# A change to a kernel

A Trainium2 kernel in Tile for eight cores. Each change is traced through the code before it is run; then its result is given, and at the end why.

## The inputs

From the reference program:

~~~python
D_MODEL = 1024
BATCH = 1
SEQ = 2048
DEPTH = 1
D_MIX = D_MODEL
D_GLA = D_MIX // 2
D_CONV = D_MIX - D_GLA
GLA_HEADS = 4
GLA_DV = D_GLA // GLA_HEADS
GLA_DK = GLA_DV // 2
GLA_DQK = GLA_HEADS * GLA_DK
GLA_LOWRANK = 16
GATE_NORMALIZER = 16.0
CHUNK = 64
CONF_KERNEL = 31
CONF_GROUPS = 4
FFN_HIDDEN = 2816
FFN_KERNEL = 3
N_MOD = 6
EPS = 1e-6
SPLITS = (GLA_DQK, 2 * GLA_DQK, 2 * GLA_DQK + D_GLA, 2 * GLA_DQK + 2 * D_GLA,
          2 * GLA_DQK + 2 * D_GLA + GLA_LOWRANK)
IN_COLS = 2 * GLA_DQK + 2 * D_GLA + GLA_LOWRANK + 2 * D_CONV
kernel_name = "hymba_gla_conformer_convffn_adaln"
_drawn_inputs = setup_float32
def setup_float32(seed: int = 0) -> dict:
    key = jax.random.key(0)
    ks = jax.random.split(key, 22)
    def nrm(k, shape, scale):
        return jax.random.normal(k, shape, jnp.float32) * scale
    F2 = 2 * FFN_HIDDEN
    return {
        "x": nrm(ks[0], (BATCH, SEQ, D_MODEL), 1.0),
        "c": nrm(ks[1], (BATCH, D_MODEL), 1.0),
        "ada_w": nrm(ks[2], (DEPTH, D_MODEL, N_MOD * D_MODEL), D_MODEL ** -0.5),
        "ada_b": nrm(ks[3], (DEPTH, N_MOD * D_MODEL), 0.02),
        "norm1_g": 1.0 + nrm(ks[4], (DEPTH, D_MODEL), 0.02),
        "w_in": nrm(ks[5], (DEPTH, D_MODEL, IN_COLS), D_MODEL ** -0.5),
        "w_alpha": nrm(ks[6], (DEPTH, GLA_LOWRANK, GLA_DQK), GLA_LOWRANK ** -0.5),
        "b_alpha": nrm(ks[7], (DEPTH, GLA_DQK), 0.1),
        "gla_norm_g": 1.0 + nrm(ks[8], (DEPTH, GLA_DV), 0.02),
        "conf_dw_w": nrm(ks[9], (DEPTH, CONF_KERNEL, D_CONV), CONF_KERNEL ** -0.5),
        "conf_dw_b": nrm(ks[10], (DEPTH, D_CONV), 0.02),
        "conf_gn_g": 1.0 + nrm(ks[11], (DEPTH, D_CONV), 0.02),
        "conf_gn_b": nrm(ks[12], (DEPTH, D_CONV), 0.02),
        "conf_pw_w": nrm(ks[13], (DEPTH, D_CONV, D_CONV), D_CONV ** -0.5),
        "conf_pw_b": nrm(ks[14], (DEPTH, D_CONV), 0.02),
        "w_out": nrm(ks[15], (DEPTH, D_MIX, D_MODEL), D_MIX ** -0.5),
        "norm2_g": 1.0 + nrm(ks[16], (DEPTH, D_MODEL), 0.02),
        "w_up": nrm(ks[17], (DEPTH, D_MODEL, F2), D_MODEL ** -0.5),
        "ffn_dw_w": nrm(ks[18], (DEPTH, FFN_KERNEL, F2), FFN_KERNEL ** -0.5),
        "ffn_dw_b": nrm(ks[19], (DEPTH, F2), 0.02),
        "w_down": nrm(ks[20], (DEPTH, FFN_HIDDEN, D_MODEL), FFN_HIDDEN ** -0.5),
        "final_g": 1.0 + nrm(ks[21], (D_MODEL,), 0.02),
    }
def setup_float32(seed=0):
    import zlib
    import numpy as np
    out = dict(_drawn_inputs(seed))
    spreads = {}
    factors = {'norm1_g': 3.88,
     'gla_norm_g': 7.395,
     'conf_dw_b': 27.143,
     'conf_gn_g': 64.0,
     'conf_gn_b': 64.0,
     'conf_pw_b': 57.264,
     'norm2_g': 13.232,
     'ffn_dw_b': 14.087,
     'final_g': 7.694}
    for name, (base, spread) in spreads.items():
        noise = np.random.default_rng([zlib.crc32(name.encode()), seed]).standard_normal(out[name].shape)
        drawn = base * np.exp(spread * noise) if base else spread * noise
        out[name] = __import__('jax').numpy.asarray(drawn.astype(out[name].dtype))
    for name, factor in factors.items():
        out[name] = (out[name] * factor).astype(out[name].dtype)
    return out
def setup_inputs():
    return {k: jnp.asarray(v).astype(jnp.bfloat16) for k, v in setup_float32(0).items()}
~~~

## The kernel

This version passes the check below. Parts that the changes do not touch are left out, as marked.

~~~python
import concourse.bass as bass
from concourse import mybir
from concourse.kernels.custom_comms.operand import get_peer_info
from concourse.libnrt import ArmIdentity
from concourse.masks import make_identity
BF = mybir.dt.bfloat16
F32 = mybir.dt.float32
AF = mybir.ActivationFunctionType
OP = mybir.AluOpType
P = 128
EPS = 1e-6
NT = 288
HALO = 32
GROUPS = [list(range(8))]
def input_shard_spec():
    return {}
def kernel(tc, ins, outs):
    nc = tc.nc
    out = outs[0]
    x = ins["x"][0]
    V, A, G, T, S = nc.vector, nc.scalar, nc.gpsimd, nc.tensor, nc.sync
    pid = nc.partition_id()
    from contextlib import ExitStack
    where = {a.logical: a.pa for a in (ArmIdentity(k, n=128) for k in range(128))}
    ET = mybir.EngineType
    with ExitStack() as es:
        wp = es.enter_context(tc.sbuf_pool(name="wp", bufs=1))
        lp = es.enter_context(tc.sbuf_pool(name="lp", bufs=1))
        ps = es.enter_context(tc.psum_pool(name="ps", bufs=6))
        mid = tc.sbuf_pool(name="mid", bufs=1)
        mp = mid.__enter__()
        es.enter_context(tc.manual_schedule(engines={ET.PE, ET.Activation, ET.SP, ET.DVE, ET.Pool}))
        def bank(name, shape=None, dtype=F32):
            return ps.tile(shape or [P, 512], dtype, tag="bank", name=name)
        def abank(name, shape=None, dtype=F32):
            return ps.tile(shape or [P, 512], dtype, tag="abank", bufs=2, name=name)
        ev1 = lp.tile([P, 8, 2], F32, name="ev1")
        ev2 = lp.tile([P, 8, 4], F32, name="ev2")
        ev3 = mp.tile([P, 8, 260], BF, name="ev3")
        ev4 = lp.tile([P, 8, 16], BF, name="ev4")
        kp_ = lambda v: v.rearrange("(k p) -> k p", p=P)
        R1 = lp.tile([24, P], BF, name="R1")
        w_in = ins["w_in"][0].rearrange("(k p) f -> p k f", p=P)
        ada = ins["ada_w"][0].rearrange("(k p) f -> p k f", p=P)
        ada1 = wp.tile([P, 8, 256], BF, tag="wup", bufs=6, name="ada1")
        xo = mp.tile([P, 2, 1024], BF, tag="a4", name="xo")
        xh = mp.tile([HALO, 1024], BF, name="xh")
        wal = lp.tile([P, 8, 16], BF, name="wal")
        walpha = lp.tile([16, 256], BF, name="walpha")
        A.dma_start(out=R1[0:8, :], in_=kp_(ins["c"][0]))
        A.preload_act_table_set("silu_and_others")
        A.dma_start(out=R1[8:16, :], in_=kp_(ins["norm1_g"][0]))
        A.dma_start(out=R1[22:24, :], in_=kp_(ins["b_alpha"][0]))
        S.dma_start(out=xo[:, 0, :], in_=x[bass.ds(pid * 256, P), :])
        S.dma_start(out=ada1[:], in_=ada[:, :, bass.ds(pid * 256, 256)])
        S.dma_start(out=xo[:, 1, :], in_=x[bass.ds(pid * 256 + P, P), :])
        hrow = ((pid + 7) % 8) * 256 + 224
        S.dma_start(out=xh[:], in_=x[bass.ds(hrow, HALO), :])
        S.dma_start(out=R1[16:18, :], in_=kp_(ins["ada_b"][0, bass.ds(pid * 256, 256)]))
        S.dma_start(out=R1[18:22, :], in_=kp_(ins["ada_b"][0, bass.ds(pid * 512 + 2048, 512)]))
        S.dma_start(out=wal[:], in_=w_in[:, :, 1536:1552])
        S.dma_start(out=walpha[:], in_=ins["w_alpha"][0])
        wqk = wp.tile([P, 8, 512], BF, tag="t0", name="wqk")
        R2 = lp.tile([113, P], BF, name="R2")
        small = []
        r0 = 0
# ... lines 67 to 72 left out
        R3 = lp.tile([88, P], BF, name="R3")
        small.append((R3[:], fdw[0:2].rearrange("t k p -> (t k) p")))
        Q = lp.tile([P, 4, 32], BF, name="Q")
# ... lines 76 to 80 left out
        def smalls(n):
            for _ in range(min(n, len(small))):
                d, sr = small.pop()
                S.dma_start(out=d, in_=sr)
# ... lines 85 to 87 left out
        wv = wp.tile([P, 8, 512], BF, tag="t1", name="wv")
# ... lines 89 to 91 left out
        for j in range(2):
            t = wp.tile([P, 8, 2, 256], BF, tag=f"t{2 + j}", name=f"wu{j}")
# ... lines 94 to 96 left out
        ada2 = wp.tile([P, 8, 512], BF, tag="wup", bufs=6, name="ada2")
        for j in range(2):
            queue.append((ada2[:, :, 256 * j:256 * j + 256], ada[:, :, bass.ds(pid * 512 + 2048 + 256 * j, 256)]))
        wg = wp.tile([P, 8, 512], BF, tag="t4", name="wg")
        for j in range(2):
            queue.append((wg[:, :, 256 * j:256 * j + 256], w_in[:, :, 1024 + 256 * j:1280 + 256 * j]))
        wpw = wp.tile([P, 4, 512], BF, tag="t5", name="wpw")
        queue.append((wpw[:], ins["conf_pw_w"][0].rearrange("(k p) f -> p k f", p=P)))
        wo = wp.tile([P, 8, 1024], BF, tag="wo", name="wo")
# ... lines 106 to 111 left out
        def need_up(j):
            t = wp.tile([P, 8, 2, 256], BF, tag="wup", bufs=6, name=f"wup{j}")
            queue.append((t[:, :, 0, :], wusrc[:, :, 256 * j:256 * j + 256]))
            queue.append((t[:, :, 1, :], wusrc[:, :, 2816 + 256 * j:2816 + 256 * j + 256]))
            wup.append(t)
        def need_down(j):
            n = 4 if j < 5 else 2
            t = wp.tile([P, n, 1024], BF, tag=f"t{j}", name=f"wd{j}")
            for hf in range(n // 2):
                queue.append((t[:, 2 * hf:2 * hf + 2, :], wdsrc[:, 4 * j + 2 * hf:4 * j + 2 * hf + 2, :]))
            wd.append(t)
        def bulk(n, after=None):
            for _ in range(n):
                dst, src = queue.pop(0)
                ld = S.dma_start(out=dst, in_=src)
                if after is not None:
                    tc.add_manual_dep(ld.ins, after.ins.name, sync, reason="order of loads")
                elif len(issued) >= 3:
                    tc.add_manual_dep(ld.ins, issued[-3].ins.name, sync, reason="order of loads")
                issued.append(ld)
        ident = lp.tile([P, P], BF, name="ident")
        make_identity(nc, ident[:])
        G.memset(Q[:], 0.0)
        warm = lp.tile([P, 256], BF, name="warm")
        V.memset(warm[:], 0.0)
        onesf = lp.tile([P, 256], F32, name="onesf")
        nhalf = lp.tile([P, 3], F32, name="nhalf")
        V.memset(nhalf[:], -0.5)
        ss = mp.tile([P, 3], F32, name="ss")
        V.memset(ss[:], 1.0)
        ones = lp.tile([P, P], BF, name="ones")
        V.memset(ones[:], 1.0 / 128.0)
        epsb = lp.tile([P, 1], F32, name="epsb")
        V.memset(epsb[:], EPS)
        tab = lp.tile([P, 32], F32, name="tab")
# ... lines 147 to 150 left out
        rmask = lp.tile([P, 8], F32, name="rmask")
        V.tensor_copy(rmask[:], tab[:, bass.ds(8 - vpid, 8)])
        onehot = lp.tile([P, 8], F32, name="onehot")
        V.tensor_copy(onehot[:], tab[:, bass.ds(24 - vpid, 8)])
        V.memset(onesf[:], 1.0)
        cent = lp.tile([P, P], BF, name="cent")
        V.tensor_scalar(cent[:], ident[:], -1.0 / 128.0, None, op0=OP.add)
        D4 = lp.tile([P, 32], BF, name="D4")
        for s in range(4):
            V.tensor_copy(D4[32 * s:32 * s + 32, :], ident[32 * s:32 * s + 32, 32 * s:32 * s + 32])
        with tc.collective(replica_groups=GROUPS, shared_outs=[ev1[:], ev2[:], ev3[:], ev4[:]], sems=4) as cc:
            def transpose_rows(R, n, name):
                pt = bank(name + "p", [P, 128], BF)
                T.transpose(pt[:, 0:n], R[0:n, :], ident[0:n, 0:n])
                return pt
            wb = bank("warmp", [P, 256])
            def warmup(n):
                for _ in range(n):
                    T.matmul(wb[:], lhsT=ident[:], rhs=warm[:], start=True, stop=True, skip_group_check=True)
            r0p = transpose_rows(R1, 8, "r0")
            warmup(8)
            cact = lp.tile([P, 8], BF, name="cact")
            A.activation(cact[:], r0p[:, 0:8], AF.Silu)
            junk = mp.tile([P, 1024], BF, tag="sp", name="junk")
            rst = mp.tile([P, 3], F32, name="rst")
            DH = mp.tile([P, 3, P], BF, tag="scT", name="DH")
            xT = lp.tile([P, 8, 256], BF, name="xT")
            def stat(t):
                n = P if t < 2 else HALO
                src = xo[:, t, :] if t < 2 else xh[:]
                A.activation(junk[0:n, :], src, AF.Square, accum_out=ss[0:n, t:t + 1])
            def scale(t):
                n = P if t < 2 else HALO
                c = slice(t, t + 1)
                V.tensor_scalar(rst[0:n, c], ss[0:n, c], 1.0 / 1024.0, EPS, op0=OP.mult, op1=OP.add)
                G.tensor_tensor(rst[0:n, c], rst[0:n, c], nhalf[0:n, c], op=OP.pow)
            def diag(t):
                n = P if t < 2 else HALO
                c = slice(t, t + 1)
                V.tensor_scalar(DH[0:n, t, 0:n], ident[0:n, 0:n], rst[0:n, c], None, op0=OP.mult)
            def raw(t):
                pt = abank("xtp", [P, 8, P], BF)
                for k in range(8):
                    T.transpose(pt[:, k, :], xo[:, t, k * P:(k + 1) * P], ident[:])
                return pt
            pt0 = raw(0)
            stat(0)
            scale(0)
            A.copy(xT[:, 0:4, 0:P], pt0[:, 0:4, :])
            diag(0)
            V.tensor_copy(xT[:, 4:8, 0:P], pt0[:, 4:8, :])
            warmup(2)
            m1p = bank("m1p", [P, 2])
            for j in range(2):
                for k in range(8):
                    T.matmul(m1p[:, j:j + 1], lhsT=ada1[:, k, j * P:(j + 1) * P], rhs=cact[:, k:k + 1],
                             start=(k == 0), stop=(k == 7))
            r1p = transpose_rows(R1, 24, "r1")
            c1 = lp.tile([P, 16], F32, name="c1")
            V.tensor_copy(c1[:], r1p[:, 8:24])
            m1 = lp.tile([P, 2], F32, name="m1")
            m1i = V.tensor_tensor(m1[:], m1p[:], c1[:, 8:10], op=OP.add)
            inc1 = cc.remote_dma_broadcast_einops(ev1[:], m1[:], remote_sem=cc.sems[0], repeat="R p f -> S p R f")
            cc.wait_inc(cc.sems[0], inc1, acquire=[ev1[:]])
            pt1 = raw(1)
            stat(1)
            stat(2)
            scale(1)
            scale(2)
            A.copy(xT[:, 0:4, P:2 * P], pt1[:, 0:4, :])
            diag(1)
            diag(2)
            V.tensor_copy(xT[:, 4:8, P:2 * P], pt1[:, 4:8, :])
            queue.insert(0, (wqk[:, :, 256:512], w_in[:, :, 256:512]))
            bulk(1, after=m1i)
            queue.insert(0, (wqk[:, :, 0:256], w_in[:, :, 0:256]))
            for _ in range(7):
                bulk(1)
                smalls(3)
            smalls(30)
            xns = [(bank if k < 6 else abank)("xnp", [P, NT]) for k in range(8)]
            def xnorm(k, t):
                if t < 2:
                    T.matmul(xns[k][:, HALO + t * P:HALO + (t + 1) * P], lhsT=xo[:, t, k * P:(k + 1) * P],
                             rhs=DH[:, t, :], start=True, stop=True, skip_group_check=True)
                else:
                    T.matmul(xns[k][:, 0:HALO], lhsT=xh[:, k * P:(k + 1) * P], rhs=DH[0:HALO, 2, 0:HALO],
                             start=True, stop=True, skip_group_check=True)
            for k in range(8):
                xnorm(k, 0)
            for _ in range(14):
                T.matmul(xns[5][:, 160:288], lhsT=ident[:], rhs=warm[:, 0:128], start=True, stop=True, skip_group_check=True)
# ... lines 243 to 247 left out
            a1 = lp.tile([P, 8], F32, name="a1")
            V.scalar_tensor_tensor(a1[:], ev1f[:, 8:16], 1.0, c1[:, 0:8], op0=OP.add, op1=OP.mult)
            nbal = lp.tile([P, 2], F32, name="nbal")
            V.tensor_scalar(nbal[:], c1[:, 14:16], -1.0, None, op0=OP.mult)
            hT = mp.tile([P, 8, NT], BF, tag="hT", name="hT")
# ... lines 253 to 258 left out
            cmask = lp.tile([P, P], BF, name="cmask")
# ... lines 260 to 262 left out
            G.memset(cmask[0:64, 64:128], 0.0)
            def proj(pt_ap, w, cols, tok):
                for k in range(8):
                    T.matmul(pt_ap, lhsT=w[:, k, cols], rhs=hT[:, k, tok], start=(k == 0), stop=(k == 7))
            alp = bank("alp", [16, 256])
            proj(alp[:], wal, slice(0, 16), own)
            alr = mp.tile([16, 256], BF, tag="alr", name="alr")
            A.copy(alr[:], alp[:])
            kp = abank("kp", [P, 2, 256])
            qpp = abank("qpp", [P, 2, 256])
            proj(kp[:, 0, :], wqk, slice(256, 384), own)
            lg = bank("lg", [P, 2, 256])
            for j in range(2):
                T.matmul(lg[:, j, :], lhsT=walpha[:, j * P:(j + 1) * P], rhs=alr[:], start=True, stop=True)
            proj(kp[:, 1, :], wqk, slice(384, 512), own)
            for j in range(2):
                proj(qpp[:, j, :], wqk, slice(j * P, (j + 1) * P), own)
            sp = mp.tile([P, 2, 256], F32, tag="sp", name="sp")
            GF = mp.tile([P, 2, 256], F32, name="GF")
            for j in range(2):
                A.activation(sp[:, j, :], lg[:, j, :], AF.Softplus, bias=nbal[:, j:j + 1], scale=-1.0)
                V.tensor_tensor_scan(GF[:, j, :], onesf[:], sp[:, j, :], 0.0, op0=OP.mult, op1=OP.add)
            GF8 = GF[:].rearrange("p j (c t) -> p (j c) t", t=64)
            ref = GF8[:, :, 31:32]
            last = GF8[:, :, 63:64]
            D1 = mp.tile([P, 8, 64], F32, tag="sp", name="D1")
            V.tensor_tensor(D1[:], GF8, ref.to_broadcast([P, 8, 64]), op=OP.subtract)
            sm = mp.tile([P, 4, 8], F32, name="sm")
            prev = mp.tile([P, 2, 4], F32, name="prev")
# ... lines 292 to 300 left out
            snd = mp.tile([P, 260], BF, name="snd")
            G.tensor_copy(snd[:, 256:258].unsqueeze(2), GF[:, :, 255:256])
            G.tensor_tensor(snd[:, 258:260].unsqueeze(2), GF[:, :, 255:256], snd[:, 256:258].unsqueeze(2), op=OP.subtract)
            E1 = mp.tile([P, 512], BF, tag="e0", name="E1")
            E2 = mp.tile([P, 512], BF, tag="e1", name="E2")
            D1f = D1[:].rearrange("p a b -> p (a b)")
            A.activation(E2[:], D1f, AF.Exp, scale=1.0 / 16.0)
            sme = mp.tile([P, 4, 8], F32, name="sme")
            A.activation(sme[:], sm[:], AF.Exp, scale=-1.0 / 16.0)
            A.activation(E1[:], D1f, AF.Exp, scale=-1.0 / 16.0)
            kg = mp.tile([P, 2, 256], BF, name="kg")
            qg = mp.tile([P, 2, 256], BF, name="qg")
            ke = mp.tile([P, 2, 256], BF, name="ke")
            qe = mp.tile([P, 2, 256], BF, name="qe")
            qi = mp.tile([P, 2, 256], BF, name="qi")
# ... lines 316 to 322 left out
            vv = mp.tile([P, 2, 512], BF, name="vv")
            def vproj(t):
                vp = bank("vp")
                for k in range(8):
                    T.matmul(vp[:], lhsT=hT[:, k, HALO + t * P:HALO + (t + 1) * P], rhs=wv[:, k, :],
                             start=(k == 0), stop=(k == 7))
                A.copy(vv[:, t, :], vp[:])
            vproj(0)
            r2p = transpose_rows(R2, 113, "r2")
            c2 = lp.tile([P, 113], F32, name="c2")
            V.tensor_copy(c2[:], r2p[:, 0:113])
            r3p = transpose_rows(R3, 88, "r3")
            c3 = lp.tile([P, 88], F32, name="c3")
# ... lines 336 to 340 left out
            wvv = mp.tile([P, P], BF, name="wvv")
            V.tensor_scalar(wvv[:], qp[:], 0.5, None, op0=OP.mult)
            WC = mp.tile([P, 8, 16, 32], BF, name="WC")
            def build_wc(ct):
                G.tensor_tensor(WC[:, :, 4 * ct:4 * ct + 4, :],
                                D4[:].unsqueeze(1).unsqueeze(1).to_broadcast([P, 8, 4, 32]),
                                wvv[:].rearrange("p (m g) -> p m g", g=16)[:, :, 4 * ct:4 * ct + 4].unsqueeze(3)
                                .to_broadcast([P, 8, 4, 32]), op=OP.mult)
# ... lines 349 to 352 left out
            u = mp.tile([P, 4, 292], BF, name="u")
            G.memset(u[:, :, 288:292], 0.0)
            U4 = mp.tile([P, 16, NT], BF, name="U4")
            ud = tc.dram_tile([512, 292], BF, name="ud")
            def uproj(ct):
                gp = bank("gp", [P, NT])
                vp2 = bank("vp2", [P, NT])
                w = wu[ct // 2]
                cols = slice((ct % 2) * P, (ct % 2 + 1) * P)
                for k in range(8):
                    T.matmul(gp[:], lhsT=w[:, k, 1, cols], rhs=hT[:, k, :], start=(k == 0), stop=(k == 7))
                th = mp.tile([P, NT], BF, tag="th", bufs=2, name="th")
                A.activation(th[:], gp[:], AF.Tanh, scale=0.5)
                for k in range(8):
                    T.matmul(vp2[:], lhsT=w[:, k, 0, cols], rhs=hT[:, k, :], start=(k == 0), stop=(k == 7))
                V.scalar_tensor_tensor(u[:, ct, 0:NT], th[:], 1.0, vp2[:], op0=OP.add, op1=OP.mult)
                V.tensor_scalar(u[:, ct, 0:HALO], u[:, ct, 0:HALO], rmask[:, 0:1], None, op0=OP.mult)
                if ct % 2:
                    c0 = ct - 1
                    S.dma_start(out=ud[c0 * P:(c0 + 2) * P, :].rearrange("(a p) t -> p a t", p=P), in_=u[:, c0:c0 + 2, :])
                    for s in range(4):
                        S.dma_start(out=U4[32 * s:32 * s + 32, 4 * c0:4 * c0 + 8, :],
                                    in_=ud[c0 * P:(c0 + 2) * P, s:s + NT].rearrange("(g c) t -> c g t", c=32))
            uproj(0)
            keT = mp.tile([P, 2, 2, P], BF, name="keT")
# ... lines 378 to 395 left out
            Ls = mp.tile([P, 2, 3, P], F32, name="Ls")
            Lb = mp.tile([P, 2, 3, P], BF, name="Lb")
            for j in range(2):
# ... lines 399 to 402 left out
                V.scalar_tensor_tensor(snd[:, j * P:(j + 1) * P], Ls[:, j, 2, :], dec(3), kv[1][:, j, 1, :],
                                       op0=OP.mult, op1=OP.add)
            inc3 = cc.remote_dma_broadcast_einops(ev3[:], snd[:], remote_sem=cc.sems[2], repeat="R p f -> S p R f")
            cc.wait_inc(cc.sems[2], inc3, acquire=[ev3[:]])
            bulk(2)
            uproj(2)
# ... lines 409 to 416 left out
            m2 = lp.tile([P, 4], F32, name="m2")
            V.tensor_tensor(m2[:], m2p[:], c1[:, 10:14], op=OP.add)
            inc2 = cc.remote_dma_broadcast_einops(ev2[:], m2[:], remote_sem=cc.sems[1], repeat="R p f -> S p R f")
            cc.wait_inc(cc.sems[1], inc2, acquire=[ev2[:]])
            ev2f = ev2[:].rearrange("p r f -> p (r f)")
            gt1, sh2, sc2, gt2 = ev2f[:, 0:8], ev2f[:, 8:16], ev2f[:, 16:24], ev2f[:, 24:32]
            bulk(3)
            scT = mp.tile([P, 2, 2, 2, P], BF, tag="scT", name="scT")
            for par in range(2):
                sc = bank("sc", [P, 2, 2, P])
                rows = slice(64 * par, 64 * par + 64)
                for j in range(2):
                    for t in range(2):
                        T.matmul(sc[:, j, t, :], lhsT=kg[rows, j, t * P:(t + 1) * P],
                                 rhs=qg[rows, j, t * P:(t + 1) * P], start=True, stop=True,
                                 tile_position=(64 * par, 0), skip_group_check=True)
                V.tensor_tensor(scT[:, par].rearrange("p j t i -> p (j t) i"), sc[:].rearrange("p j t i -> p (j t) i"),
                                cmask[:].unsqueeze(1).to_broadcast([P, 4, P]), op=OP.mult)
            sg = mp.tile([P, 2, 2, 256], BF, name="sg")
            gps = {}
            def gate(j, par):
                if par == 0:
                    gps[j] = bank("gp2", [P, 2, 256])
                h = 2 * j + par
                proj(gps[j][:, par, :], wg, slice(h * P, (h + 1) * P), own)
            def gate_act(j):
                tg = mp.tile([P, 512], BF, tag="sqo", bufs=2, name="tg")
                gf = gps[j][:].rearrange("p a b -> p (a b)")
                A.activation(tg[:], gf, AF.Tanh, scale=0.5)
                V.scalar_tensor_tensor(sg[:, j].rearrange("p a b -> p (a b)"), tg[:], 1.0, gf, op0=OP.add, op1=OP.mult)
            gate(0, 0)
            gate(0, 1)
            mg = mp.tile([P, 2, 8], F32, name="mg")
# ... lines 450 to 453 left out
            cum = mp.tile([P, 2, 8], F32, name="cum")
            for j in range(2):
                V.tensor_tensor_scan(cum[:, j, :], onesf[:, 0:8], mg[:, j, :], 0.0, op0=OP.mult, op1=OP.add)
            cf = mp.tile([P, 2, 8], F32, name="cf")
            V.tensor_tensor(cf[:], cum[:], cum[:, :, 7:8].to_broadcast([P, 2, 8]), op=OP.subtract)
            A.activation(cf[:], cf[:], AF.Exp, scale=1.0 / 16.0)
            V.tensor_tensor(cf[:], cf[:], rmask[:].unsqueeze(1).to_broadcast([P, 2, 8]), op=OP.mult)
            Sin = mp.tile([P, 2, P], F32, name="Sin")
            Sb = mp.tile([P, 2, P], BF, name="Sb")
            gate_act(0)
            A.preload_act_table_set("natural_log_exp_and_others")
            oT = [abank("oT0", [P, 2, 256]), abank("oT1", [P, 2, 256])]
            def o_intra():
                for par in range(2):
                    for j in range(2):
                        h = 2 * j + par
                        for t in range(2):
                            T.matmul(oT[par][:, j, t * P:(t + 1) * P], lhsT=vv[:, t, h * P:(h + 1) * P],
                                     rhs=scT[:, par, j, t, :], start=(j == 0 and t == 0), stop=False,
                                     skip_group_check=True)
            def o_local():
                for par in range(2):
                    rows = slice(64 * par, 64 * par + 64)
                    for j in range(2):
                        for c in range(1, 4):
                            T.matmul(oT[par][:, j, 64 * c:64 * c + 64], lhsT=Lb[rows, j, c - 1, :],
                                     rhs=qe[rows, j, 64 * c:64 * c + 64], start=False, stop=False,
                                     tile_position=(64 * par, 0), skip_group_check=True)
            def o_prior():
                for par in range(2):
                    rows = slice(64 * par, 64 * par + 64)
                    for j in range(2):
                        T.matmul(oT[par][:, j, :], lhsT=Sb[rows, j, :], rhs=qi[rows, j, :], start=False, stop=(j == 1),
                                 tile_position=(64 * par, 0), skip_group_check=True)
            u2 = mp.tile([P, 4, 256], BF, name="u2")
            su = mp.tile([P, 4, 256], BF, name="su")
            ce, va, sqs, cns = {}, {}, {}, {}
            def conv(ct):
                cp = bank("cp", [P, 256])
                for m in range(8):
                    for q in range(4):
                        g = 4 * ct + q
                        T.matmul(cp[32 * q:32 * q + 32, :], lhsT=WC[:, m, g, :],
                                 rhs=U4[:, g, 2 + 4 * m:2 + 4 * m + 256], start=(m == 0), stop=(m == 7),
                                 tile_position=(0, 32 * q), skip_group_check=True)
                A.activation(u2[:, ct, :], cp[:], AF.Identity, bias=dwb[:, ct:ct + 1])
            def center(j):
                ce[j] = bank("ce", [P, 2, 256])
                for i in range(2):
                    T.matmul(ce[j][:, i, :], lhsT=cent[:], rhs=u2[:, 2 * j + i, :], start=True, stop=True)
                sqs[j] = mp.tile([P, 512], BF, tag="sq", bufs=2, name="sq")
                A.activation(sqs[j][:], ce[j][:].rearrange("p a b -> p (a b)"), AF.Square)
            lns = {}
            def variance(j):
                va[j] = bank("va")
                T.matmul(va[j][:], lhsT=ones[:], rhs=sqs[j][:], start=True, stop=True)
                lns[j] = mp.tile([P, 512], F32, tag="ln", bufs=2, name="ln")
            def rs_ln(j):
                A.activation(lns[j][:], va[j][:], AF.Ln, bias=epsb[:])
            def rs_exp(j):
                A.activation(lns[j][:], lns[j][:], AF.Exp, scale=-0.5)
                cns[j] = mp.tile([P, 2, 256], BF, tag="cn", bufs=2, name="cn")
                V.tensor_tensor(cns[j][:].rearrange("p a b -> p (a b)"), ce[j][:].rearrange("p a b -> p (a b)"), lns[j][:],
                                op=OP.mult)
            def gnsilu(j):
                for i in range(2):
                    ct = 2 * j + i
                    A.activation(su[:, ct, :], cns[j][:, i, :], AF.Silu, bias=gnb[:, ct:ct + 1], scale=gng[:, ct:ct + 1])
            def combine():
                for r in range(7):
                    for j in range(2):
                        src = ev3[:, r, j * P:(j + 1) * P]
                        if r == 0:
                            V.tensor_scalar(Sin[:, j, :], src, cf[:, j, 0:1], None, op0=OP.mult)
                        else:
                            V.scalar_tensor_tensor((Sb if r == 6 else Sin)[:, j, :], src, cf[:, j, r:r + 1], Sin[:, j, :],
                                                   op0=OP.mult, op1=OP.add)
# ... lines 531 to 551 left out
            for par in range(2):
                sq = mp.tile([P, 512], BF, tag=f"e{par}", name="sqq")
                A.activation(sq[:], oT[par][:].rearrange("p a b -> p (a b)"), AF.Square)
                osq.append(sq)
            gate_act(1)
            A.preload_act_table_set("natural_log_exp_and_others")
            hglag = mp.tile([P, 1], F32, name="hglag")
            V.tensor_scalar(hglag[:], glag, 0.5, None, op0=OP.mult)
            a2 = lp.tile([P, 8], F32, name="a2")
            V.scalar_tensor_tensor(a2[:], sc2, 1.0, n2g, op0=OP.add, op1=OP.mult)
            yT = mp.tile([P, 8, 256], BF, tag="b4", name="yT")
# ... lines 563 to 568 left out
            for par in range(2):
                t = bank("vao")
                T.matmul(t[:], lhsT=ones[:], rhs=osq[par][:], start=True, stop=True)
                vao.append(t)
            for co in range(4):
                src = pps[co // 2][:, co % 2, :]
                if co % 2:
                    A.activation(yT[:, 4 + co, :], src, AF.Identity, bias=pwb[:, co:co + 1])
                else:
                    V.tensor_scalar(yT[:, 4 + co, :], src, pwb[:, co:co + 1], None, op0=OP.add)
            for par in range(2):
                ln = mp.tile([P, 512], F32, tag="ln", bufs=2, name="lno")
                A.activation(ln[:], vao[par][:], AF.Ln, bias=epsb[:])
                A.activation(ln[:], ln[:], AF.Exp, scale=-0.5)
                on = mp.tile([P, 2, 256], BF, tag="cn", bufs=2, name="on")
# ... lines 584 to 592 left out
            x1T = lp.tile([P, 8, 256], BF, name="x1T")
            x1q = mp.tile([P, 8, 256], BF, tag="a4", name="x1q")
            yp = [bank(f"yp{d}", [P, 2, 256]) for d in range(4)]
            msp = bank("msp", [P, 256])
            def yproj(d, ks):
                for k in ks:
                    T.matmul(yp[d // 2][:, d % 2, :], lhsT=wo[:, k, d * P:(d + 1) * P], rhs=yT[:, k, :],
                             start=(d % 2 == 0 and k == 4), stop=(k == 3), skip_group_check=True)
            def mean_square(d):
                T.matmul(msp[:], lhsT=ones[:], rhs=x1q[:, order[d], :], start=(d == 0), stop=(d == 7))
            for d in range(8):
                yproj(d, range(4, 8))
            gt2b = lp.tile([P, 1024], BF, name="gt2b")
            gt2c = mp.tile([P, 8, P], BF, tag="WC", name="gt2c")
            G.tensor_copy(gt2c[:], gt2.unsqueeze(2).to_broadcast([P, 8, P]))
            order = (0, 2, 4, 6, 1, 3, 5, 7)
            for n, d in enumerate(order):
                yproj(d, range(0, 4))
                V.scalar_tensor_tensor(x1T[:, d, :], yp[d // 2][:, d % 2, :], gt1[:, d:d + 1], xT[:, d, :],
                                       op0=OP.mult, op1=OP.add)
                A.activation(x1q[:, d, :], x1T[:, d, :], AF.Square)
                if n >= 2:
                    mean_square(n - 2)
                if n == 3:
                    for hh in range(2):
                        gb = abank("gb")
                        for e in range(4):
                            T.matmul(gb[:, e * P:(e + 1) * P], lhsT=gt2c[:, 4 * hh + e, :], rhs=ident[:], start=True, stop=True)
                        (V.tensor_copy if hh else A.copy)(gt2b[:, hh * 512:(hh + 1) * 512], gb[:])
            xps = [abank("x1p", [P, 1024], BF) for _ in range(2)]
            def x1_transpose(ds):
                for t in range(2):
                    for d in ds:
                        T.transpose(xps[t][:, d * P:(d + 1) * P], x1T[:, d, t * P:(t + 1) * P], ident[:])
# ... lines 627 to 634 left out
            ln2 = mp.tile([P, 256], F32, tag="ln", bufs=2, name="ln2")
            A.activation(ln2[:], msp[:], AF.Ln, bias=epsb[:], scale=0.125)
            rs2 = mp.tile([P, 256], BF, tag="alr", name="rs2")
            A.activation(rs2[:], ln2[:], AF.Exp, scale=-0.5)
            h2T = lp.tile([P, 8, 258], BF, name="h2T")
            hm = mp.tile([P, 8, 256], BF, tag="hT", name="hm")
            hl = lp.tile([P, 8, 2], BF, name="hl")
            for d in range(8):
                V.tensor_tensor(hm[:, d, :], x1T[:, d, :], rs2[:], op=OP.mult)
                if d % 2:
                    A.activation(h2T[:, d, 2:258], hm[:, d, :], AF.Identity, bias=sh2[:, d:d + 1], scale=a2[:, d:d + 1])
                else:
                    V.tensor_scalar(h2T[:, d, 2:258], hm[:, d, :], a2[:, d:d + 1], sh2[:, d:d + 1], op0=OP.mult, op1=OP.add)
            V.tensor_copy(hl[:], h2T[:, :, 256:258])
            inc4 = cc.remote_dma_broadcast_einops(ev4[:], hl[:].rearrange("p a b -> p (a b)"), remote_sem=cc.sems[3],
                                                  repeat="R p f -> S p R f")
            cc.wait_inc(cc.sems[3], inc4, acquire=[ev4[:]])
# ... lines 652 to 660 left out
            hsel = lp.tile([P, 8, 16], F32, name="hsel")
            V.tensor_tensor(hsel[:], ev4[:], onehot[:].unsqueeze(2).to_broadcast([P, 8, 16]), op=OP.mult)
            hsum = lp.tile([P, 16], F32, name="hsum")
# ... lines 664 to 667 left out
        ev5 = [[fp.tile([P, 8, 512], BF, name=f"ev5_{t}{h}") for h in range(2)] for t in range(2)]
        gT = fp.tile([P, 22, 256], BF, name="gT")
        x1k = fp.tile([P, 2, 1024], BF, name="x1k")
        fgb = fp.tile([P, 1024], BF, name="fgb")
        S.dma_start(out=fgb[:], in_=ins["final_g"][:].partition_broadcast(P))
# ... lines 673 to 678 left out
        with tc.collective(replica_groups=GROUPS, shared_outs=[e[:] for p_ in ev5 for e in p_], sems=4) as cc:
# ... lines 680 to 684 left out
            dp = {}
            def down_half(t, hid, hh):
                T.matmul(dp[t][hh][:], lhsT=gT[:, hid, t * P:(t + 1) * P],
                         rhs=wd[hid // 4][:, hid % 4, hh * 512:(hh + 1) * 512],
                         start=(hid == 0), stop=(hid == 21))
            def down(t, hid):
                down_half(t, hid, 0)
                down_half(t, hid, 1)
# ... lines 693 to 700 left out
            def product():
                i, sz, zc = pend.pop(0)
                G.tensor_tensor(gT[:, i, :], sz[:], zc[:], op=OP.mult)
            for i in range(22):
                zs = []
                for gv in range(2):
# ... lines 707 to 715 left out
                    za = fp.tile([P, 256], BF, tag="za", bufs=4, name="za")
                    A.activation(za[:], z[:, 2:258], AF.Identity, bias=fb[:, f:f + 1], scale=fw2[:, f:f + 1])
                    zb = fp.tile([P, 256], BF, tag="zb", bufs=4, name="zb")
                    V.scalar_tensor_tensor(zb[:], z[:, 1:257], fw1[:, f:f + 1], za[:], op0=OP.mult, op1=OP.add)
                    zc = fp.tile([P, 256], BF, tag="zc", bufs=4, name="zc")
                    V.scalar_tensor_tensor(zc[:], z[:, 0:256], fw0[:, f:f + 1], zb[:], op0=OP.mult, op1=OP.add)
                    zs.append(zc)
                sz = fp.tile([P, 256], BF, tag="sz", bufs=3, name="sz")
# ... lines 724 to 738 left out
            def residual(t, hh):
                if hh == 0:
                    x2s[t] = fp.tile([P, 1024], BF, tag="x2", bufs=2, name="x2")
                    s2s[t] = fp.tile([P, 2], F32, tag="s2", bufs=2, name="s2")
                    xgs[t] = fp.tile([P, 1024], BF, tag="xg", bufs=2, name="xg")
                hs = slice(hh * 512, (hh + 1) * 512)
                tm = fp.tile([P, 512], BF, tag="tm", bufs=2, name="tm")
                V.tensor_tensor(tm[:], dp[t][hh][:], gt2b[:, hs], op=OP.mult)
                V.tensor_tensor(x2s[t][:, hs], tm[:], x1k[:, t, hs], op=OP.add)
                jk = fp.tile([P, 512], BF, tag="jk", bufs=2, name="jk")
                A.activation(jk[:], x2s[t][:, hs], AF.Square, accum_out=s2s[t][:, hh:hh + 1])
                V.tensor_tensor(xgs[t][:, hs], x2s[t][:, hs], fgb[:, hs], op=OP.mult)
            def finish(t):
                r = fp.tile([P, 1], F32, tag="r", bufs=2, name="r")
# ... lines 753 to 755 left out
                o = fp.tile([P, 1024], BF, tag="o", bufs=2, name="o")
# ... lines 757 to 759 left out
                for arm in tc.SwitchCoreId([ET.Pool, ET.SP], n=128):
# ... lines 761 to 768 left out
                    else:
                        S.dma_start(out=ov[t][:, 0, :], in_=o[:])
                        if t == 0:
                            cc.wait_entry_barrier(synchronizes=[e[:] for p_ in ev5 for e in p_])
                        inc = sum(bin(get_peer_info(where[arm.logical + q], home).peer_dma_mask).count("1")
                                  for q in range(1, 8))
                        for hh in range(2):
                            cc.wait_inc(cc.sems[2 * t + hh], inc, acquire=[ev5[t][hh][:]])
                            S.dma_start(out=ov[t][:, 1:8, hh * 512:(hh + 1) * 512], in_=ev5[t][hh][:, 1:8, :])
            dp[1] = [bank("d10"), bank("d11")]
# ... lines 779 to 787 left out
~~~

## The check

Each version is built for the chip and then run in the instruction-level simulator with its race detector on. The run must end, and the outputs must be finite and agree with the reference within bounds. A version can fail by a data race, a semaphore race, a deadlock, NaN or inf, wrong values, a read of memory that it has not written, or a refusal by the build. The simulator fills memory that was never written with NaN and refuses most reads of bytes that still belong to an earlier tile. Tile gives a tile its slot at its first write; tiles of one tag take their slots in the order in which the code first writes them, while other ready work may be reordered; a deadlock over slots is found when the kernel is built.

## Change 1, to the kernel above

~~~diff
--- before.py
+++ after.py
@@ -163,14 +163,15 @@
                 pt = bank(name + "p", [P, 128], BF)
                 T.transpose(pt[:, 0:n], R[0:n, :], ident[0:n, 0:n])
                 return pt
-            wb = bank("warmp", [P, 256])
+            rp = bank("rp", [P, 128], BF)
+            wb = bank("wb", [P, 264])
             def warmup(n):
                 for _ in range(n):
-                    T.matmul(wb[:], lhsT=ident[:], rhs=warm[:], start=True, stop=True, skip_group_check=True)
-            r0p = transpose_rows(R1, 8, "r0")
+                    T.matmul(wb[:, 0:256], lhsT=ident[:], rhs=warm[:], start=True, stop=True, skip_group_check=True)
+            T.transpose(rp[:, 64:72], R1[0:8, :], ident[0:8, 0:8])
             warmup(8)
             cact = lp.tile([P, 8], BF, name="cact")
-            A.activation(cact[:], r0p[:, 0:8], AF.Silu)
+            A.activation(cact[:], rp[:, 64:72], AF.Silu)
             junk = mp.tile([P, 1024], BF, tag="sp", name="junk")
             rst = mp.tile([P, 3], F32, name="rst")
             DH = mp.tile([P, 3, P], BF, tag="scT", name="DH")
@@ -199,28 +200,28 @@
             A.copy(xT[:, 0:4, 0:P], pt0[:, 0:4, :])
             diag(0)
             V.tensor_copy(xT[:, 4:8, 0:P], pt0[:, 4:8, :])
-            warmup(2)
-            m1p = bank("m1p", [P, 2])
+            warmup(3)
+            m1p = wb[:, 256:258]
             for j in range(2):
                 for k in range(8):
                     T.matmul(m1p[:, j:j + 1], lhsT=ada1[:, k, j * P:(j + 1) * P], rhs=cact[:, k:k + 1],
-                             start=(k == 0), stop=(k == 7))
-            r1p = transpose_rows(R1, 24, "r1")
+                             start=(k == 0), stop=(k == 7), skip_group_check=True)
+            T.transpose(rp[:, 0:24], R1[0:24, :], ident[0:24, 0:24])
             c1 = lp.tile([P, 16], F32, name="c1")
-            V.tensor_copy(c1[:], r1p[:, 8:24])
+            V.tensor_copy(c1[:], rp[:, 8:24])
             m1 = lp.tile([P, 2], F32, name="m1")
-            m1i = V.tensor_tensor(m1[:], m1p[:], c1[:, 8:10], op=OP.add)
+            m1i = V.tensor_tensor(m1[:], m1p, c1[:, 8:10], op=OP.add)
             inc1 = cc.remote_dma_broadcast_einops(ev1[:], m1[:], remote_sem=cc.sems[0], repeat="R p f -> S p R f")
             cc.wait_inc(cc.sems[0], inc1, acquire=[ev1[:]])
             pt1 = raw(1)
             stat(1)
             stat(2)
             scale(1)
+            V.tensor_copy(xT[:, 0:4, P:2 * P], pt1[:, 0:4, :])
+            V.tensor_copy(xT[:, 4:8, P:2 * P], pt1[:, 4:8, :])
+            diag(1)
             scale(2)
-            A.copy(xT[:, 0:4, P:2 * P], pt1[:, 0:4, :])
-            diag(1)
             diag(2)
-            V.tensor_copy(xT[:, 4:8, P:2 * P], pt1[:, 4:8, :])
             queue.insert(0, (wqk[:, :, 256:512], w_in[:, :, 256:512]))
             bulk(1, after=m1i)
             queue.insert(0, (wqk[:, :, 0:256], w_in[:, :, 0:256]))
@@ -228,7 +229,7 @@
                 bulk(1)
                 smalls(3)
             smalls(30)
-            xns = [(bank if k < 6 else abank)("xnp", [P, NT]) for k in range(8)]
+            xns = [(bank if k > 1 else abank)("xnp", [P, NT]) for k in range(8)]
             def xnorm(k, t):
                 if t < 2:
                     T.matmul(xns[k][:, HALO + t * P:HALO + (t + 1) * P], lhsT=xo[:, t, k * P:(k + 1) * P],
@@ -236,10 +237,10 @@
                 else:
                     T.matmul(xns[k][:, 0:HALO], lhsT=xh[:, k * P:(k + 1) * P], rhs=DH[0:HALO, 2, 0:HALO],
                              start=True, stop=True, skip_group_check=True)
-            for k in range(8):
+            for k in (2, 3, 4, 5, 6, 7, 0, 1):
                 xnorm(k, 0)
-            for _ in range(14):
-                T.matmul(xns[5][:, 160:288], lhsT=ident[:], rhs=warm[:, 0:128], start=True, stop=True, skip_group_check=True)
+            for _ in range(5):
+                T.matmul(xns[2][:, 160:288], lhsT=ident[:], rhs=warm[:, 0:128], start=True, stop=True, skip_group_check=True)
             for k in range(8):
                 xnorm(k, 1)
             for k in range(8):
@@ -264,19 +265,21 @@
             def proj(pt_ap, w, cols, tok):
                 for k in range(8):
                     T.matmul(pt_ap, lhsT=w[:, k, cols], rhs=hT[:, k, tok], start=(k == 0), stop=(k == 7))
-            alp = bank("alp", [16, 256])
-            proj(alp[:], wal, slice(0, 16), own)
+            alp = abank("alp", [16, 256])
+            kp = abank("kp", [P, 2, 256])
+            for k in range(8):
+                T.matmul(alp[:], lhsT=wal[:, k, :], rhs=hT[:, k, own], start=(k == 0), stop=(k == 7))
+                for j in range(2):
+                    T.matmul(kp[:, j, :], lhsT=wqk[:, k, 256 + j * P:384 + j * P], rhs=hT[:, k, own],
+                             start=(k == 0 and j == 0), stop=(k == 7), skip_group_check=True)
             alr = mp.tile([16, 256], BF, tag="alr", name="alr")
             A.copy(alr[:], alp[:])
-            kp = abank("kp", [P, 2, 256])
+            lg = bank("lg", [P, 2, 256])
             qpp = abank("qpp", [P, 2, 256])
-            proj(kp[:, 0, :], wqk, slice(256, 384), own)
-            lg = bank("lg", [P, 2, 256])
+            proj(qpp[:, 0, :], wqk, slice(0, P), own)
             for j in range(2):
                 T.matmul(lg[:, j, :], lhsT=walpha[:, j * P:(j + 1) * P], rhs=alr[:], start=True, stop=True)
-            proj(kp[:, 1, :], wqk, slice(384, 512), own)
-            for j in range(2):
-                proj(qpp[:, j, :], wqk, slice(j * P, (j + 1) * P), own)
+            proj(qpp[:, 1, :], wqk, slice(P, 2 * P), own)
             sp = mp.tile([P, 2, 256], F32, tag="sp", name="sp")
             GF = mp.tile([P, 2, 256], F32, name="GF")
             for j in range(2):
@@ -370,6 +373,7 @@
                 if ct % 2:
                     c0 = ct - 1
                     S.dma_start(out=ud[c0 * P:(c0 + 2) * P, :].rearrange("(a p) t -> p a t", p=P), in_=u[:, c0:c0 + 2, :])
+                    bulk(1)
                     for s in range(4):
                         S.dma_start(out=U4[32 * s:32 * s + 32, 4 * c0:4 * c0 + 8, :],
                                     in_=ud[c0 * P:(c0 + 2) * P, s:s + NT].rearrange("(g c) t -> c g t", c=32))
@@ -404,7 +408,6 @@
                                        op0=OP.mult, op1=OP.add)
             inc3 = cc.remote_dma_broadcast_einops(ev3[:], snd[:], remote_sem=cc.sems[2], repeat="R p f -> S p R f")
             cc.wait_inc(cc.sems[2], inc3, acquire=[ev3[:]])
-            bulk(2)
             uproj(2)
             uproj(3)
             for j in range(2):
@@ -433,7 +436,7 @@
                 V.tensor_tensor(scT[:, par].rearrange("p j t i -> p (j t) i"), sc[:].rearrange("p j t i -> p (j t) i"),
                                 cmask[:].unsqueeze(1).to_broadcast([P, 4, P]), op=OP.mult)
             sg = mp.tile([P, 2, 2, 256], BF, name="sg")
-            gps = {}
+            gps, tgs = {}, {}
             def gate(j, par):
                 if par == 0:
                     gps[j] = bank("gp2", [P, 2, 256])
@@ -443,6 +446,9 @@
                 tg = mp.tile([P, 512], BF, tag="sqo", bufs=2, name="tg")
                 gf = gps[j][:].rearrange("p a b -> p (a b)")
                 A.activation(tg[:], gf, AF.Tanh, scale=0.5)
+                tgs[j] = (tg, gf)
+            def gate_mul(j):
+                tg, gf = tgs[j]
                 V.scalar_tensor_tensor(sg[:, j].rearrange("p a b -> p (a b)"), tg[:], 1.0, gf, op0=OP.add, op1=OP.mult)
             gate(0, 0)
             gate(0, 1)
@@ -461,6 +467,7 @@
             Sin = mp.tile([P, 2, P], F32, name="Sin")
             Sb = mp.tile([P, 2, P], BF, name="Sb")
             gate_act(0)
+            gate_mul(0)
             A.preload_act_table_set("natural_log_exp_and_others")
             oT = [abank("oT0", [P, 2, 256]), abank("oT1", [P, 2, 256])]
             def o_intra():
@@ -551,8 +558,18 @@
             osq = []
             for par in range(2):
                 sq = mp.tile([P, 512], BF, tag=f"e{par}", name="sqq")
-                A.activation(sq[:], oT[par][:].rearrange("p a b -> p (a b)"), AF.Square)
+                of = oT[par][:].rearrange("p a b -> p (a b)")
+                V.tensor_tensor(sq[:], of, of, op=OP.mult)
                 osq.append(sq)
+            gt2b = lp.tile([P, 1024], BF, name="gt2b")
+            gt2c = mp.tile([P, 8, P], BF, tag="WC", name="gt2c")
+            G.tensor_copy(gt2c[:], gt2.unsqueeze(2).to_broadcast([P, 8, P]))
+            gbs = []
+            for hh in range(2):
+                gb = bank("gb")
+                for e in range(4):
+                    T.matmul(gb[:, e * P:(e + 1) * P], lhsT=gt2c[:, 4 * hh + e, :], rhs=ident[:], start=True, stop=True)
+                gbs.append(gb)
             gate_act(1)
             A.preload_act_table_set("natural_log_exp_and_others")
             hglag = mp.tile([P, 1], F32, name="hglag")
@@ -572,10 +589,8 @@
                 vao.append(t)
             for co in range(4):
                 src = pps[co // 2][:, co % 2, :]
-                if co % 2:
-                    A.activation(yT[:, 4 + co, :], src, AF.Identity, bias=pwb[:, co:co + 1])
-                else:
-                    V.tensor_scalar(yT[:, 4 + co, :], src, pwb[:, co:co + 1], None, op0=OP.add)
+                V.tensor_scalar(yT[:, 4 + co, :], src, pwb[:, co:co + 1], None, op0=OP.add)
+            gate_mul(1)
             for par in range(2):
                 ln = mp.tile([P, 512], F32, tag="ln", bufs=2, name="lno")
                 A.activation(ln[:], vao[par][:], AF.Ln, bias=epsb[:])
@@ -600,11 +615,11 @@
                              start=(d % 2 == 0 and k == 4), stop=(k == 3), skip_group_check=True)
             def mean_square(d):
                 T.matmul(msp[:], lhsT=ones[:], rhs=x1q[:, order[d], :], start=(d == 0), stop=(d == 7))
-            for d in range(8):
-                yproj(d, range(4, 8))
-            gt2b = lp.tile([P, 1024], BF, name="gt2b")
-            gt2c = mp.tile([P, 8, P], BF, tag="WC", name="gt2c")
-            G.tensor_copy(gt2c[:], gt2.unsqueeze(2).to_broadcast([P, 8, P]))
+            for k in range(4, 8):
+                for d in range(8):
+                    yproj(d, (k,))
+            for hh in range(2):
+                A.copy(gt2b[:, hh * 512:(hh + 1) * 512], gbs[hh][:])
             order = (0, 2, 4, 6, 1, 3, 5, 7)
             for n, d in enumerate(order):
                 yproj(d, range(0, 4))
@@ -613,12 +628,6 @@
                 A.activation(x1q[:, d, :], x1T[:, d, :], AF.Square)
                 if n >= 2:
                     mean_square(n - 2)
-                if n == 3:
-                    for hh in range(2):
-                        gb = abank("gb")
-                        for e in range(4):
-                            T.matmul(gb[:, e * P:(e + 1) * P], lhsT=gt2c[:, 4 * hh + e, :], rhs=ident[:], start=True, stop=True)
-                        (V.tensor_copy if hh else A.copy)(gt2b[:, hh * 512:(hh + 1) * 512], gb[:])
             xps = [abank("x1p", [P, 1024], BF) for _ in range(2)]
             def x1_transpose(ds):
                 for t in range(2):
@@ -639,16 +648,19 @@
             h2T = lp.tile([P, 8, 258], BF, name="h2T")
             hm = mp.tile([P, 8, 256], BF, tag="hT", name="hm")
             hl = lp.tile([P, 8, 2], BF, name="hl")
+            hlf = lp.tile([P, 8, 2], F32, name="hlf")
+            V.tensor_tensor(hlf[:], x1T[:, :, 254:256], rs2[:, 254:256].unsqueeze(1).to_broadcast([P, 8, 2]), op=OP.mult)
+            V.tensor_tensor(hlf[:], hlf[:], a2[:].unsqueeze(2).to_broadcast([P, 8, 2]), op=OP.mult)
+            V.tensor_tensor(hl[:], hlf[:], sh2.unsqueeze(2).to_broadcast([P, 8, 2]), op=OP.add)
+            inc4 = cc.remote_dma_broadcast_einops(ev4[:], hl[:].rearrange("p a b -> p (a b)"), remote_sem=cc.sems[3],
+                                                  repeat="R p f -> S p R f")
+            cc.wait_inc(cc.sems[3], inc4, acquire=[ev4[:]])
             for d in range(8):
                 V.tensor_tensor(hm[:, d, :], x1T[:, d, :], rs2[:], op=OP.mult)
                 if d % 2:
                     A.activation(h2T[:, d, 2:258], hm[:, d, :], AF.Identity, bias=sh2[:, d:d + 1], scale=a2[:, d:d + 1])
                 else:
                     V.tensor_scalar(h2T[:, d, 2:258], hm[:, d, :], a2[:, d:d + 1], sh2[:, d:d + 1], op0=OP.mult, op1=OP.add)
-            V.tensor_copy(hl[:], h2T[:, :, 256:258])
-            inc4 = cc.remote_dma_broadcast_einops(ev4[:], hl[:].rearrange("p a b -> p (a b)"), remote_sem=cc.sems[3],
-                                                  repeat="R p f -> S p R f")
-            cc.wait_inc(cc.sems[3], inc4, acquire=[ev4[:]])
             A.preload_act_table_set("silu_and_others")
             pre = []
             for n in range(6):
~~~

### Trace

1. The hunks in order.
 - Warm-up: `rp` (128 bf16 columns) and `wb` (264 fp32 columns, 1056 bytes) replace `r0p`, `warmp`, `m1p` and `r1p`; tag "bank".
 - Second x tile: the `xT` copies of `pt1` go to V, and `diag(1)`/`scale(2)` move.
 - `xns`: k = 2..7 in "bank", 0 and 1 in "abank"; 5 dummies into `xns[2]`.
 - `alp`/`kp` are interleaved, `alp` goes to "abank", and `qpp` is split around `lg`.
 - `bulk(2)` becomes `bulk(1)` in `uproj(1)` and `uproj(3)`.
 - `gate_act` is split; `gate_mul(1)` comes later.
 - `sqq`: an A Square becomes a V `tensor_tensor` of `of` with `of`.
 - `gt2c`/`gb` come earlier, with `gb` in "bank"; the copies to `gt2b` are on A after `yproj`.
 - The `yT` bias is all on V; `yproj` runs k outer.
 - `hl` is computed through `hlf`, and broadcast 4 is sent before the `h2T` loop.

2. `rp` and `wb`. Does sharing a bank destroy a value? `T.transpose(rp[:, 64:72], ...)` is read by `A.activation(cact[:], rp[:, 64:72], ...)`; the later transpose writes 0:24, and `c1` reads 8:24. Bits are cleared, not data, and every span is even and word-aligned. Tile orders two engines on one bank of one tensor. In `wb` the warm-ups fill 0:256 and `m1p` is 256:258. Column 256 runs k = 0..7 to its end before column 257 starts, so the second start clears the bits of a finished sum. `m1` reads both columns afterwards. Closed by the loop order, j outside k.

3. Second tile. V runs the affine of `scale(1)`, two copies of `pt1` (one PSUM input each), `diag(1)`, the affine of `scale(2)`, then `diag(2)`. G's power for t = 1 needs only V's affine; t = 2 needs A's `stat(2)`. No instruction waits on a later one of V. The removed A copy has its replacement on V over the same 0:4 range. Closed.

4. `xns`. First writes in "bank": `rp`, `wb`, then six tiles for k = 2..7, the last two taking slots freed by `cact`/`c1` and `m1`. "abank" gives `pt0`, `pt1`, then k = 0, 1, which wait for the V copies. The dummies cover `xns[2]` columns 160:288; `xnorm(2, 1)` writes exactly HALO + 128 = 160 to 288 afterwards. Closed by that write. The readers of `xns` are left out.

5. `alp` and `kp` take the two abank slots after `xns[0]` and `xns[1]`. At k = 0, j = 0 the start clears `kp`'s bank; j = 1 has start False, finds clear bits and overwrites; k = 1..7 add. `alp` is another bank. This is the idiom that the Trainium skill's PSUM page allows: the first flag only once per bank, with disjoint columns. `qpp` is the third abank tile and waits for `A.copy(alr[:], alp[:])`, which needs no later PE work. `lg` then reads `alr`. Closed.

6. Loads. Two entries are still popped, at ct = 1 and ct = 3, both before the m2 block. The eight earlier pops in the printed lines include both halves of `wqk`; some queue-building lines are left out, so the exact entry is not formed. Order of entries and total are unchanged at `uproj(3)`. No fault shows.

7. Square of the output. `of = oT[par][:].rearrange(...)`, and `oT = [abank("oT0", ...), abank("oT1", ...)]` lie in the PSUM pool. `V.tensor_tensor(sq[:], of, of, op=OP.mult)` therefore has two tensor inputs, both in PSUM. Is that legal on VectorE? The Trainium skill's PSUM page says a VectorE instruction may take at most one tensor input from PSUM; given two, the chip reads the second as zeros without an error. Neither exception fits: these are [128, 512] tensors, not pointer scalars, and not a match pair. Being the same address twice is not listed as an exception.

8. Do other V instructions show the form as usable? `u` takes `th` (SBUF) with `vp2`; `sg` takes `tg` with `gf`; `cns` takes `ce` with `lns`; `x1T` takes `yp` with `xT`. Each has one PSUM tensor, so nothing printed vouches for two. If the instruction were accepted and the second input read as zeros, `sq` is 0 for both par, `vao` is 0, `Ln` sees only EPS, and the factor becomes (1e-6)^-0.5 = 1000 in place of the true normaliser. That would be finite and far wrong. If the builder holds to the operand rule, it stops first.

9. Bank slots with `gb` and the late `gate_mul(1)`. Live near the end can be `gps[1]`, two `pps`, two `gb` and `vao` 0: six. `vao` 1 waits for one of them. V reaches the `yT` biases, which need only `pps`, then `gate_mul(1)`, which needs only `tg` and `gf`; both free slots. `yp` may wait for `gb`; the A copies into `gt2b` follow the Ln and Exp of `vao` and do not depend on `yproj`. No cycle in the printed lines. `gt2c` waits for the release of `WC`, whose conv calls are left out (531-551).

10. `yproj`. At k = 4, d = 0 clears yp0's bank and d = 1 overwrites on clear bits; d = 2, 4, 6 do the same in their banks; k = 5..7 and then 0..3 add, and stop falls at k = 3. Closed by `start=(d % 2 == 0 and k == 4)`.

11. `hlf`. Token columns 254:256 of `x1T` and `rs2` are what `h2T[:, :, 256:258]` held. `rs2`, `a2` and `sh2` are written earlier, and all V inputs are in SBUF. `hl` [128, 8, 2] flattens to 16 columns, matching `ev4`. The increment and its wait move together. Closed.

12. Weighing. Accumulation groups, slots and the moved broadcast close. The square with two PSUM tensors breaks an operand rule on every schedule and is met first at build; if the build let it through, wrong values would follow on a simulator modelling zeros, or a pass on one that reads both inputs. The forecast is a refusal by the build.

Verdict before the run: the build refuses it (chance of passing: 29 in 100).

### Result

The version was refused by the build.

~~~text
AssertionError: tensor_tensor: in0 and in1 cannot both be in PSUM; an instruction reads at most one non-scalar input from PSUM (copy one to SBUF first)
~~~

## Trying a fix

Step 7 found this fault: the message's in0 and in1 are both `of`, a view of the PSUM tile `oT[par]`. One factor must come from SBUF while the square stays on V, so `sq` first takes a copy and is then multiplied in place. Step 8's printed instructions need no mending.

~~~diff
--- before.py
+++ after.py
@@ -560,5 +560,6 @@
                 sq = mp.tile([P, 512], BF, tag=f"e{par}", name="sqq")
                 of = oT[par][:].rearrange("p a b -> p (a b)")
-                V.tensor_tensor(sq[:], of, of, op=OP.mult)
+                V.tensor_copy(sq[:], of)
+                V.tensor_tensor(sq[:], sq[:], of, op=OP.mult)
                 osq.append(sq)
             gt2b = lp.tile([P, 1024], BF, name="gt2b")
~~~

Each V instruction now reads one PSUM tensor, and no tile or slot is added. One factor is rounded to bf16 before the product, a small error that the mean over 128 values damps. The multiply covers its own input exactly, element by element. The refusal came before the earlier `gb` tiles, the k-outer `yproj` and `hlf` were built; a slot cycle or space overrun there is the main risk, though the printed lines show neither. Chance of passing: 82 in 100.

The patched version passed the check.

The run confirms that `sq` may be copied from PSUM and then multiplied in place by `of`, and that the rest of the change passes with it; the patched version was not run on a chip. The patch cures the fault, since each V instruction now has only one tensor input in PSUM, and keeps the square on V. It adds one V instruction per `par` and gives up the full precision of one factor. The printed lines show no other place to mend.

## Why change 1 failed

The deciding rule is that a VectorE instruction takes at most one tensor input from PSUM. The Trainium skill's PSUM page states it, and the builder asserts it. Naming the same bytes twice earns no exemption. Before the change, `A.activation(sq[:], ..., AF.Square)` protected these lines: it squares a single tensor input, so moving the square to the Vector engine turned one read into two.

On a chip. The build refuses this version, so no program exists and nothing reaches a chip.

The trace in hindsight. The forecast was right, and by the right cause. Steps 7 and 8 decided it, and both hold. The result settles the doubt left in steps 8 and 12, whether the builder enforces the rule: it does. Step 4 left the readers of `xns` open, step 6 the queue entries, and step 9 the conv calls, all in left-out lines. The patched version, which keeps every other part of the change, passed, so none of these fails the check.

To carry over. When an elementwise operation moves from the Scalar to the Vector engine, count its tensor inputs that lie in PSUM: there may be at most one, and a square written as x times x with x in PSUM has two, although both are the same tile.
